# A change to a kernel

A Trainium2 kernel in raw Bass. Each change is traced through the code before it is run; then its result is given, and at the end why.

## The inputs

From the reference program:

~~~python
D_MODEL = 1024
BATCH = 1
SEQ = 1024
DEPTH = 1
GRID_W = 64
CTX_LEN = 256
N_HEADS = 8
N_KV_HEADS = 2
HEAD_DIM = 64
GROUP = N_HEADS // N_KV_HEADS
ATTN_W = N_HEADS * HEAD_DIM
KV_W = N_KV_HEADS * HEAD_DIM
WINDOW = 128
BLOCK = 128
HYENA_W = D_MODEL // 2
HYENA_ORDER = 2
FILTER_BANDS = 16
FILTER_EMB = 1 + 2 * FILTER_BANDS
FILTER_HIDDEN = 64
DECAY_TARGET = 1e-2
FAST_DECAY_PCT = 0.3
SLOW_DECAY_PCT = 1.5
ROPE_BASE = 10000.0
AXIS_ROT = HEAD_DIM // 2
N_EXPERTS = 16
EC_CAPACITY = 2
D_FF = 2048
N_BRANCHES = 2
EPS = 1e-6
NEG = -1e30
OFF_Q = 3 * HYENA_W
OFF_K = OFF_Q + ATTN_W
OFF_V = OFF_K + KV_W
OFF_G = OFF_V + KV_W
IN_W = OFF_G + N_BRANCHES * D_MODEL
kernel_name = 'hybrid_hyena_swa_ec_dit_layer'
~~~

The reference program's inputs, by name, type and shape:

~~~text
x: float32 [1, 1024, 1024]
c: float32 [1, 1024]
ctx: float32 [1, 256, 1024]
c_ctx: float32 [1024]
ada_w: float32 [1, 1024, 6144]
ada_b: float32 [1, 6144]
norm1: float32 [1, 1024]
norm2: float32 [1, 1024]
w_in: float32 [1, 1024, 4352]
conv_w: float32 [1, 3, 1536]
conv_b: float32 [1, 1536]
filt_w1: float32 [1, 33, 64]
filt_b1: float32 [1, 64]
filt_w2: float32 [1, 64, 64]
filt_b2: float32 [1, 64]
filt_w3: float32 [1, 64, 64]
filt_b3: float32 [1, 64]
filt_freq: float32 [1, 64]
filt_out: float32 [1, 64, 2048]
hyena_bias: float32 [1, 2, 512]
q_norm: float32 [1, 64]
k_norm: float32 [1, 64]
attn_sink: float32 [1, 8]
w_branch_a: float32 [1, 512, 1024]
w_branch_b: float32 [1, 512, 1024]
w_out: float32 [1, 1024, 1024]
router: float32 [1, 1024, 16]
w_gate: float32 [1, 16, 1024, 2048]
w_up: float32 [1, 16, 1024, 2048]
w_down: float32 [1, 16, 2048, 1024]
~~~

## The kernel

This version passes the check below. Parts that the changes do not touch are left out, as marked.

~~~python
from contextlib import ExitStack
import numpy as np
import concourse.bass as bass
from concourse import mybir
P = 128
D = 1024
L = 1024
LC = 256
KD = D // P
NT = L // P
NTC = LC // P
NTA = NT + NTC
LA = L + LC
HY = 512
NCH = HY // P
HC = HY // 2
# ... lines 17 to 25 left out
NE = 16
CAP = 2 * L // NE
AFF = 32 + NE
FF = 2048
BANDS = 16
EMB = 1 + 2 * BANDS
FH = 64
# ... lines 33 to 39 left out
GRID_W = 64
NG = NH + NKV
# ... lines 42 to 47 left out
U32 = mybir.dt.uint32
# ... lines 49 to 54 left out
G_UNITS = 2 * D // UW
UNITS = QKV_UNITS + HY_UNITS + G_UNITS
FH2 = FF // D
HU = 4
# ... lines 59 to 64 stand in the diff
def unit_column(u):
    if u < QKV_UNITS:
# ... lines 67 to 70 left out
def shape_constants():
# ... lines 72 to 76 left out
    lo, hi = np.log(1e-2) / 1.5, np.log(1e-2) / 0.3
# ... lines 78 to 80 left out
    row = np.repeat(np.arange(L // GRID_W, dtype=f), GRID_W)
    col = np.tile(np.arange(GRID_W, dtype=f), L // GRID_W)
    inv = (f(10000.0) ** (-np.arange(0, ROT, 2, dtype=f) / f(ROT))).astype(f)
    ang = np.concatenate([row[:, None] * inv, col[:, None] * inv], axis=-1).astype(f)
    fq = np.pi * (2 * np.arange(LQ)[None, :] + 1) / (2 * L)
    angles = [fq * (4 * np.arange(LQ)[:, None] + q) for q in range(4)]
    dft = np.stack([m for a in angles for m in (np.cos(a), np.sin(a))])
# ... lines 88 to 98 stand in the diff
        "rope_sin": np.sin(ang).astype(f),
        "dft": by_partition(np.concatenate([dft, -dft[6:8]])),
        "idft": by_partition(dft.transpose(0, 2, 1)),
    }
def build(nc, A, out):
    root = ExitStack()
    with root:
        taken = []
        def sem(name):
            taken.append(nc.alloc_semaphore(name=name))
            return taken[-1]
# ... lines 110 to 113 left out
        def scope(stack):
            def sb(name, shape, dt=F32):
                return stack.enter_context(nc.sbuf_tensor(name, shape, dt))
            def ps(name, shape, dt=F32):
                return stack.enter_context(nc.psum_tensor(name, shape, dt))
            return sb, ps
        g = {"nc": nc, "sem": sem, "scope": scope, "A": A, "out": out}
        sb, _ = scope(root)
# ... lines 122 to 126 left out
        g["ident"] = sb("ident", [P, P])
# ... lines 128 to 134 left out
        right, filters = ExitStack(), ExitStack()
        g["hid"] = right.enter_context(nc.sbuf_tensor("hid", [H2, L // 2], F32, side="right"))
        with ExitStack() as s12:
# ... lines 138 to 140 left out
            with ExitStack() as s:
# ... lines 142 to 166 left out
                g["tf"] = right.enter_context(nc.sbuf_tensor("dft_in", [P, 10, FC, LQ], F32, side="right"))
# ... lines 168 to 173 left out
        with ExitStack() as s:
# ... lines 175 to 183 left out
            with ExitStack() as below:
                sbw, _ = scope(below)
# ... lines 186 to 191 stand in the diff
            with ExitStack() as below:
                g["mT_hi"], g["mT_lo"] = (below.enter_context(nc.sbuf_tensor(n, [P, KD, L], F32R, side="right"))
# ... lines 194 to 199 stand in the diff
            g["idx"] = sbe("idx", [P, NE], U32)
            g["gate"] = sbe("gate", [P, NE])
            experts(g)
def three(pe, out, a_hi, a_lo, b_hi, b_lo, start, stop):
    pe.matmul(out, a_hi, b_hi, start=start, stop=False)
    pe.matmul(out, a_hi, b_lo, start=False, stop=False)
    return pe.matmul(out, a_lo, b_hi, start=False, stop=stop)
def front(g):
    nc, sem, A = g["nc"], g["sem"], g["A"]
    ident, ones, cols1, cols2, mod = g["ident"], g["ones"], g["cols1"], g["cols2"], g["mod"]
# ... lines 210 to 218 left out
    first, last = {}, {}
    for i, (u, _, _) in enumerate(groups):
        first.setdefault(u, i)
        last[u] = i + 1
# ... lines 223 to 227 left out
    with ExitStack() as s:
        sb, ps = g["scope"](s)
# ... lines 230 to 233 left out
        ssq, root, rstd = (sb(n, [P, NTA, NG]) for n in ("ssq", "q_root", "rstd"))
# ... lines 235 to 238 left out
        with ExitStack() as below:
            sbb, _ = g["scope"](below)
# ... lines 241 to 282 left out
        x_t, h_f, h_f_act, hi_ready, lo_ready = sem("x_t"), sem("h_f"), sem("h_f_act"), sem("h_hi_ready"), sem("h_lo_ready")
# ... lines 284 to 292 left out
        turned, part_hi, part_lo = sem("turned_early"), sem("turned_hi"), sem("turned_lo")
# ... lines 294 to 304 left out
        KEY_TILES = ((NT, NT + 1, 0, 1), (2, 3, 4, 5), (6, 7))
# ... lines 306 to 420 left out
                def high_part(u):
                    act.wait_ge(w_in[u % 2], 16 * (u // 2 + 1))
                    if u >= 2:
                        act.wait_ge(group_done, last[u - 2])
                    act.activation(w_hi[u % 2][:], w[:, u % 2], ACT.Copy).then_inc(w_hi_ready, 1)
# ... lines 426 to 597 left out
                def low_part(i):
                    h, k = GROUPS[i]
                    a, n = tokens(h)
                    dve.wait_ge(hi_ready, i + 1)
                    dve.tensor_tensor(h_lo[:, k, a:a + n], hf[:, i % 3, :n], h_hi[:, k, a:a + n].bitcast(F32),
                                      ALU.subtract).then_inc(lo_ready, 1)
# ... lines 604 to 887 left out
def inverse_root(dve, act_root, step, at, v, root, r, tmp, roots=1):
# ... lines 889 to 900 left out
    nc, sem, A = g["nc"], g["sem"], g["A"]
    ident, qkv = g["ident"], g["qkv"]
# ... lines 903 to 905 left out
        sb, ps = g["scope"](s)
# ... lines 907 to 921 left out
        p_q, p_w, p_c, p_o = (ps(n, [P, 512]) for n in ("p_turned", "p_window", "p_context", "p_o"))
# ... lines 923 to 933 left out
        def first_column(n):
            return 512 - P * len(blocks(n))
# ... lines 936 to 1093 left out
                def fill(count):
                    for _ in range(count):
                        pe.matmul(p_c[:], ident[:], qkv[:, 0, 0:512], start=True, stop=True)
# ... lines 1097 to 1197 left out
def class_sum(pe, out, table, x, c, first=True, last=True):
    for h in range(FC):
        mm = pe.matmul(out, table[:, h, P * c:P * c + P], x[:, h], start=first and h == 0, stop=last and h == FC - 1)
    return mm
def spectra(g, KS, ti):
    nc, sem, A = g["nc"], g["sem"], g["A"]
# ... lines 1204 to 1206 left out
        sb, ps = g["scope"](s)
# ... lines 1208 to 1211 left out
        pj = ps("p_k", [P, 4, 2, 512])
# ... lines 1213 to 1348 left out
    nc, sem, A = g["nc"], g["sem"], g["A"]
    ident, ya, tf = g["ident"], g["ya"], g["tf"]
# ... lines 1351 to 1353 left out
        sb, ps = g["scope"](s)
# ... lines 1355 to 1359 left out
        gate = sb("gate_in", [P, 2, L])
# ... lines 1361 to 1363 left out
        pj = ps("p_j", [P, 2, 512])
        p_b = ps("p_branch", [P, 2, 512])
# ... lines 1366 to 1371 left out
        step, spec_ready = sem("wave_step"), sem("spec_ready")
# ... lines 1373 to 1598 left out
def merge(g):
    nc, sem, A = g["nc"], g["sem"], g["A"]
    ident, mod, A2, ring = g["ident"], g["mod"], g["A2"], g["ring"]
# ... lines 1602 to 1607 left out
    with ExitStack() as s:
        sb, ps = g["scope"](s)
        sb("merge_inputs", [P, 3, NCH, D])
        with ExitStack() as below:
            x_parts = g["scope"](below)[0]("x_parts", [P, NCH, 512], F32R)
        x_new = sb("x_new", [P, XB, D])
        second = slice(512, L)
        ya_lo = [g["ya_r"][:, c, second] for c in range(NCH)]
        yb_lo = [g["yb_r"][:, c, second] for c in range(NCH)]
        ya_hi = [x_parts[:, c] for c in range(NCH)]
        yb_hi = [g["late_r"][:, 0], g["late_r"][:, 1], g["yb_r"][:, 2, 0:512], g["yb_r"][:, 3, 0:512]]
        step = sb("m_step", [P, D])
# ... lines 1620 to 1625 stand in the diff
        ss, rt, rs, tmp = (sb(n, [P, NT]) for n in ("ss2", "rt2", "rs2", "tmp2"))
        parts = sb("ss2_parts", [P, 2, NT])
        router = sb("router_w", [P, KD, NE])
        scaled, shift = sb("router_scaled", [P, KD, NE]), sb("router_shift", [P, NE])
# ... lines 1630 to 1635 stand in the diff
        mb_in = [sem(f"mb_in{i}") for i in range(2)]
        xr_in = [sem(f"xr_in{i}") for i in range(XB)]
# ... lines 1638 to 1643 left out
        v_step, rt_ready, xn_ready = sem("v2_step"), sem("rt2_ready"), sem("xn2_ready")
        h_ready = sem("h2_ready")
# ... lines 1646 to 1652 stand in the diff
        NO = KD
        jobs = [("m", i) for i in range(M)]
# ... lines 1655 to 1663 left out
        def half(n):
            return slice(512 * n, 512 * n + 512)
# ... lines 1666 to 1671 stand in the diff
                for i in range(M):
                    if i >= 2:
# ... lines 1674 to 1677 left out
                    if h == 0:
                        sp.dma_start(mb[:, i % 2], g["mb_dram"][P * j:P * j + P, :]).then_inc(mb_in[i % 2], 16)
# ... lines 1680 to 1685 stand in the diff
                        sp.wait_ge(x_stored[t % XB], 16 * (t // XB))
                        sp.wait_ge(xn_ready, t - XB + 1)
                        sp.wait_ge(job, n_job[("h", t - XB)])
                    sp.dma_start(x_new[:, t % XB], A["x"][0, P * t:P * t + P, :]).then_inc(xr_in[t % XB], 16)
# ... lines 1690 to 1702 left out
            def _(pe):
                def project(t, n):
# ... lines 1705 to 1710 left out
                    for k in range(KD):
                        if t == 0 and n == 0 and k in (0, 6, 7):
                            pe.wait_ge(wo_low, max(k + 1, 6))
                        at = slice(P * t, P * t + P)
# ... lines 1715 to 1718 left out
                for kind, t in jobs:
# ... lines 1720 to 1755 left out
                    else:
# ... lines 1757 to 1764 left out
                        for k in range(KD):
                            if k % 4 == 0:
                                pe.wait_ge(h_ready, 2 * t + k // 4 + 1)
                            mm = pe.matmul(logit_bank(t), h2[:, t % 2, k, :], scaled[:, k, :],
# ... lines 1769 to 1777 stand in the diff
                    act.activation(wo_hi[:, k, half(n)], wo[:, k, half(n)], ACT.Copy).then_inc(wo_high, 1)
                act.wait_ge(g["merge_in"], 48)
                for y, y_hi in ((ya, ya_hi), (yb, yb_hi)):
                    for c in range(NCH):
                        act.activation(y_hi[c], y[:, c, second], ACT.Copy).then_inc(y_high, 1)
                for i in range(M):
                    h, j = divmod(i, KD)
                    if i < KD:
                        for w, w_hi in ((wa, wa_hi), (wb, wb_hi)):
                            act.activation(w_hi[i], w[:, :, P * i:P * i + P], ACT.Copy).then_inc(w_high, 1)
# ... lines 1788 to 1796 left out
                    act.activation(mT_hi[:, j, half(h)], ta[:, i % 2], ACT.Copy).then_inc(mt_hi, 1)
                for k in range(NO):
                    out_high(k, 1)
                def square(t, n):
# ... lines 1801 to 1803 left out
                    act.activation(junk[:, half(n)], x_new[:, t % XB, half(n)], ACT.Square,
                                   accum_out=parts[:, n, t:t + 1]).then_inc(sq_ready, 1)
                def root(t):
                    act.wait_ge(v_step, 7 * t + 2)
                    act.activation(rt[:, t:t + 1], ss[:, t:t + 1], ACT.Sqrt).then_inc(rt_ready, 1)
                def turned(t, n):
# ... lines 1810 to 1829 left out
                turned(NT - 1, 0)
                square(NT - 1, 1)
                root(NT - 1)
                turned(NT - 1, 1)
# ... lines 1834 to 1843 stand in the diff
                    column = slice(P * j, P * j + P)
                    pool.wait_ge(w_high, n + 1)
# ... lines 1846 to 1850 left out
            def _(dve):
                def out_low(k, n):
                    dve.wait_ge(wo_high, NO * n + k + 1)
                    dve.tensor_tensor(wo_lo[:, k, half(n)], wo[:, k, half(n)], wo_hi[:, k, half(n)].bitcast(F32),
                                      ALU.subtract).then_inc(wo_low, 1)
                def gated(i):
# ... lines 1857 to 1866 left out
                    second = mb[:, i % 2] if i < KD else b[:, 1]
# ... lines 1868 to 1907 left out
                def normed_rows(t):
                    dve.wait_ge(xnew_ready, 2 * t + 2)
                    if t >= 2:
                        dve.wait_ge(xn_stored[t % 2], 16 * (t // 2))
                    dve.tensor_scalar(xn[:, t % 2, :], x_new[:, t % XB, :], rs[:, t:t + 1], None, ALU.mult)\
                       .then_inc(xn_ready, 1)
# ... lines 1914 to 1933 left out
                dve.wait_ge(lg_ready, NT)
                dve.tensor_reduce(mxl[:], lg[:], AX, ALU.max).then_inc(sm_step, 1)
# ... lines 1936 to 1941 stand in the diff
                dve.reciprocal(sm[:], sm[:]).then_inc(sm_step, 1)
                dve.wait_ge(sm_step, 4)
                dve.wait_ge(aff_zero, 1)
                for h in range(2):
                    tiles = slice(h * NT // 2, (h + 1) * NT // 2)
# ... lines 1947 to 1955 stand in the diff
        w = g["A"]["w_gate"] if q < HU else g["A"]["w_up"]
        rows, columns = slice(256 * (q % HU), 256 * (q % HU) + 256), slice(D * c, D * c + D)
    else:
        j = i - GU
        w, rows, columns = g["A"]["w_down"], slice(256 * j, 256 * j + 256), slice(0, D)
    src = w[0][bass.ds(e, 1), rows, columns].rearrange("e (k p) n -> p (e k) n", p=P)
    sp.dma_start(g["ring"][:, i % RAW].rearrange("p (k n) -> p k n", k=2), src).then_inc(g["raw_in"][i % RAW], 16)
def experts(g):
    nc, sem, A = g["nc"], g["sem"], g["A"]
    aff = g["affT"]
    ident, A2, mod, g2row = g["ident"], g["A2"], g["mod"], g["g2row"]
# ... lines 1967 to 1999 stand in the diff
        pool_passed = sem("pool_passed")
        def each_expert(eng, body, first=True, last=True):
            body(0, True, False)
            with eng.Fori(1, NE - 1) as e:
                body(e, False, False)
            body(NE - 1, False, True)
        with nc.Block() as block:
            @block.sync
            def _(sp):
                def body(e, first, last):
# ... lines 2010 to 2017 stand in the diff
            def _(pool):
                pool.memset(mirror[:], 0.0).then_inc(mirror_zero, 1)
                pool.wait_ge(mirror_zero, 1)
                pool.affine_select(out=mirror[:], in_=mirror[:], compare_op=ALU.not_equal, fill=1.0, base=1 - P,
                                   pattern=[[1, P]], channel_multiplier=1).then_inc(mirror_ready, 1)
                def gather(e):
                    pool.wait_ge(idx_ready, e + 1)
                    pool.sem_inc(pool_passed, 1)
                    pool.indirect_dma_start(out=xe[:], out_offset=None, in_=g["xn2_dram"][:, :],
                                            in_offset=bass.IndirectOffsetOnAxis(ap=idx_e[:, 0:1], axis=0))\
                        .then_inc(gathered, 16)
# ... lines 2029 to 2034 left out
                def body(e, first, last):
# ... lines 2036 to 2039 left out
                    pool.wait_ge(yo_ready, e + 1)
# ... lines 2041 to 2044 left out
                    pool.wait_ge(yo_ready, e + 2)
# ... lines 2046 to 2050 left out
                pool.wait_ge(added, 16 * NE + 16)
            @block.scalar
            def _(act):
                def high_part(e, i, before=None):
                    act.wait_ge(raw_in[i % RAW], 16 * (EU // RAW * e + i // RAW + 1))
                    if not before:
                        act.wait_ge(unit_done, EU * e + i - PARTS + 1)
                    act.activation(r_hi[:, i % PARTS], ring[:, i % RAW], ACT.Copy).then_inc(hi_ready, 1)
                def turn_x(e, q, n, bank):
                    act.wait_ge(turn, n + 1)
                    for k in range(4):
                        ins = act.activation(xf[:, q, k, :], p_t[:, bank, P * k:P * k + P], ACT.Identity,
                                             bias=mod[:, 24 + 4 * q + k, 0:1], scale=A2[:, 4 * q + k:4 * q + k + 1])
                    ins.then_inc(turn_f, 1)
                    act.wait_ge(turn_f, 2 * e + q + 1)
# ... lines 2066 to 2073 stand in the diff
                            if not (first and c == 0):
                                act.wait_ge(turn, turns(e, 1) if c else turns(e, 3) - TURNS)
                            act.activation(au[:], p_a[:], ACT.Silu).then_inc(silu_ready, 1)
                        if i in TURN_AT:
                            q = TURN_AT[i]
                            if q >= 4:
                                if not last:
                                    turn_x(e + 1, q - 4, turns(e, q) - 1, q % 2)
                                continue
# ... lines 2083 to 2124 stand in the diff
                        if i in TURN_AT:
                            q = TURN_AT[i]
                            n = turns(e, q)
                            if q >= 4:
# ... lines 2129 to 2138 stand in the diff
                                half = slice(512 * h, 512 * h + 512) if last else h
                                dve.wait_ge(unit_done, EU * e + EU - 1 + h if last else EU * e + EU)
# ... lines 2141 to 2177 stand in the diff
                def turn_x(e, q, n, bank):
                    if q == 0:
                        pe.wait_ge(gathered, 16 * (e + 1))
                    if not (isinstance(n, int) and n < 2):
                        pe.wait_ge(turn_lo, n - 1)
                    for k in range(4):
                        mm = pe.transpose(p_t[:, bank, P * k:P * k + P], xe[:, P * (4 * q + k):P * (4 * q + k) + P],
                                          ident[:])
                    mm.then_inc(turn, 1)
                def turn_a(e, q, n):
                    pe.wait_ge(au_ready, FH2 * e + q // 2 + 1)
                    pe.wait_ge(turn_lo, n - 1)
                    for k in range(4):
                        mm = pe.transpose(p_t[:, q % 2, P * k:P * k + P], au[:, q % 2, P * k:P * k + P], ident[:])
# ... lines 2192 to 2204 stand in the diff
                                pe.wait_ge(au_ready, FH2 * e + c)
                            for k in range(2):
# ... lines 2207 to 2214 stand in the diff
                                pe.wait_ge(turn_lo, turns(e, (i - GU) // 2))
                                pe.wait_ge(lo_ready, EU * e + EU)
                            for k in range(4):
                                kk, slot = FF // P - 4 + k, (EU - 2 + k // 2) % PARTS
                                at = slice(D * (k % 2) + 512 * h, D * (k % 2) + 512 * h + 512)
                                mm = three(pe, p_y[:, 512 * h:512 * h + 512], a_hi[:, kk, :], a_lo[:, kk, :],
# ... lines 2221 to 2228 stand in the diff
                                kk = 2 * j + k
                                for h in range(2):
                                    at = slice(D * k + 512 * h, D * k + 512 * h + 512)
# ... lines 2232 to 2237 stand in the diff
                            if q < 4:
# ... lines 2239 to 2261 stand in the diff
def turns(e, q):
    return TURNS * e + q + 3
# ... lines 2264 to 2266 left out
def kernel(**inputs):
# ... lines 2268 to 2272 left out
    A = {n[3:]: nc.dram_tensor(n, a.shape, mybir.dt.from_np(a.dtype), kind="ExternalInput").ap()
# ... lines 2274 to 2278 left out
~~~

## The check

Each version is built for the chip and then run in the instruction-level simulator with its race detector on. The run must end, and the outputs must be finite and agree with the reference within bounds. A version can fail by a data race, a semaphore race, a deadlock, NaN or inf, wrong values, a read of memory that it has not written, or a refusal by the build. The simulator fills memory that was never written with NaN and refuses most reads of bytes that still belong to an earlier tile.

## Change 1, to the kernel above

~~~diff
--- before.py
+++ after.py
@@ -59,6 +59,7 @@
 GU = 2 * HU * FH2
 EU = GU + FF // 256
 RAW, PARTS = 12, 4
+NATIVE = 12
 AHEAD = 3
 TURNS = 6
 TURN_AT = {8: 0, 9: 1, 16: 2, 17: 3, 19: 4, 20: 5}
@@ -88,11 +89,16 @@
     def by_partition(m):
         return np.ascontiguousarray(m.reshape(len(m), LQ // P, P, LQ).transpose(2, 0, 1, 3).reshape(P, -1)).astype(f)
     sel = np.zeros((NH, GRP, P), f)
+    numbers = np.zeros((P, 2 * P + 2 * NT), f)
+    numbers[:, :P] = np.arange(P)[None, :]
+    numbers[:, P:2 * P] = np.arange(P)[None, :] >= np.arange(P)[:, None]
+    numbers[:, 2 * P::2] = P * np.arange(NT)[None, :] + np.arange(P)[:, None]
     for j in range(GRP):
         for kv in range(NKV):
             sel[NKV * j + kv, j, HD * kv:HD * kv + HD] = 1.0
     return {
         "sel": sel.reshape(NH, -1),
+        "numbers": numbers,
         "feat": np.ascontiguousarray(feat[order].T),
         "decay": np.ascontiguousarray((decay[order] / f(L)).reshape(NT, P, HY).transpose(1, 0, 2).reshape(P, -1)),
         "rope_cos": np.cos(ang).astype(f),
@@ -186,6 +192,10 @@
                 g["yb"], g["wa"], g["wb"] = (sbw(n, [P, NCH, D]) for n in ("yb_in", "w_a", "w_b"))
             hyena(g, right, filters)
             with ExitStack() as below:
+                g["first_index"] = below.enter_context(nc.sbuf_tensor("first_index", [P, 1], U32, side="right"))
+            pad = root.enter_context(nc.sbuf_tensor("right_pad", [P, 104], F32, side="right"))
+            g["first_gate"] = pad[:, 0:1]
+            with ExitStack() as below:
                 g["late_r"] = below.enter_context(nc.sbuf_tensor("late_parts", [P, 2, L // 2], F32R, side="right"))
             g["late"] = root.enter_context(nc.sbuf_tensor("late", [P, L], F32, side="right"))
             g["affT"] = g["late"][0:AFF, 0:L // 2]
@@ -194,6 +204,7 @@
                                           for n in ("mT_hi", "mT_lo"))
             g["ring"] = root.enter_context(nc.sbuf_tensor("ring", [P, RAW, 2048], F32, side="right"))
             g["raw_in"] = [sem(f"raw_in{i}") for i in range(RAW)]
+            g["idx_ready"] = sem("idx_ready")
             merge(g)
         with ExitStack() as s:
             sbe, _ = scope(s)
@@ -1620,6 +1631,8 @@
         mb = step[:].rearrange("p (b n) -> p b n", b=2)
         xn = sb("x_normed", [P, 2, D])
         gates = xn[:].rearrange("p b (v n) -> p b v n", v=2)
+        with ExitStack() as below:
+            above = g["scope"](below)[0]("above", [P, 4 * KD * P], BF16)
         h2 = sb("h2", [P, 2, KD, P])
         ta, tb = (h2[:, i].rearrange("p k n -> p (k n)").rearrange("p (b n) -> p b n", b=2) for i in range(2))
         junk = g["late"]
@@ -1630,6 +1643,12 @@
         lg, ex = sb("lg", [P, NT, NE]), sb("ex", [P, NT, NE])
         aff = sb("aff", [P, NT // 2, AFF])
         mxl, sm = sb("mxl", [P, NT]), sb("sml", [P, NT])
+        numbers = sb("numbers_in", [P, 2 * P + 2 * NT])
+        slots, later = numbers[:, 0:P], numbers[:, P:2 * P]
+        pairs = numbers[:, 2 * P:].rearrange("p (t v) -> p t v", v=2)
+        counts = sb("counts", [P, 3, NT])
+        minus = sb("minus", [P, 2], BF16)
+        chosen = step[:].rearrange("p (t n) -> p t n", n=P)
         pj = ps("p_m", [P, 4, 2, 512])
         o_in, r_in = sem("wo_in"), sem("router_in")
         gates_in = [sem(f"gates_in{i}") for i in range(2)]
@@ -1646,7 +1665,10 @@
         scaled_ready, shift_ready, lg_ready = sem("router_scaled"), sem("router_shift"), sem("lg_ready")
         sm_step, exp_done = sem("sm_step"), sem("ex_ready")
         aff_zero = sem("aff_zero")
-        aff_t = sem("aff_t")
+        aff_t, aff_copied = sem("aff_t"), sem("aff_copied")
+        numbers_in, minus_ready, row_spread = sem("numbers_in"), sem("minus_ready"), sem("row_spread")
+        above_ready, counted, below_counted = sem("above_ready"), sem("counted"), sem("below_counted")
+        pairs_ready, chosen_ready, picked = sem("pairs_ready"), sem("chosen_ready"), sem("picked")
         x_stored = g["x_stored"] = [sem(f"x_stored{i}") for i in range(XB)]
         xn_stored = g["xn_stored"] = [sem(f"xn_stored{i}") for i in range(2)]
         M = 2 * KD
@@ -1666,6 +1688,14 @@
         shift_bank = pj[:, 3, 1, NT * NE:NT * NE + NE]
         def logit_bank(t):
             return pj[:, 3, t % 2, NE * t:NE * t + NE]
+        row = pj[:, 0].rearrange("p a n -> p (a n)")
+        below_bank, pick_bank = pj[:, 1, 0, 0:NT - 1], pj[:, 1, 1, 0:2]
+        def first_column(t):
+            at = 32 * (t // (NT // 2))
+            return aff[:, t % (NT // 2), at:at + 1]
+        def above_tile(t):
+            at = P * (t * (t - 1) // 2)
+            return above[:, at:at + P * (t + 1)]
         with nc.Block() as block:
             @block.sync
             def _(sp):
@@ -1680,6 +1710,7 @@
                     if i == 1:
                         sp.dma_start(wo, A["w_out"][0].rearrange("(c p) n -> p c n", p=P)).then_inc(o_in, 16)
                         sp.dma_start(router[:], A["router"][0].rearrange("(c p) n -> p c n", p=P)).then_inc(r_in, 16)
+                        sp.dma_start(numbers[:], A["numbers"]).then_inc(numbers_in, 16)
                 sp.wait_ge(job, M)
                 for t in range(NT):
                     if t >= XB:
@@ -1769,9 +1800,24 @@
                                            start=k == 0, stop=k == KD - 1)
                     mm.then_inc(job, 1)
                 pe.wait_ge(sm_step, 6)
+                for t in range(NT):
+                    pe.transpose(row[:, P * t:P * t + P], first_column(t).broadcast_to([P, P]), ident[:])\
+                      .then_inc(row_spread, 1)
                 for t in range(NT // 2):
                     mm = pe.transpose(pj[0:AFF, 2, 0, P * t:P * t + P], aff[:, t, :], ident[:])
                 mm.then_inc(aff_t, 1)
+                pe.wait_ge(minus_ready, 1)
+                for t in range(1, NT):
+                    pe.wait_ge(above_ready, t + 1)
+                    for n in range(t):
+                        mm = pe.matmul(below_bank[:, n:n + 1], above_tile(t)[:, P * n:P * n + P], minus[:, 0:1],
+                                       start=t == 1 and n == 0, stop=t == NT - 1)
+                mm.then_inc(below_counted, 1)
+                pe.wait_ge(pairs_ready, 2)
+                for t in range(NT):
+                    pe.wait_ge(chosen_ready, t + 1)
+                    mm = pe.matmul(pick_bank, chosen[:, t], pairs[:, t], start=t == 0, stop=t == NT - 1)
+                mm.then_inc(picked, 1)
             @block.scalar
             def _(act):
                 def out_high(k, n):
@@ -1834,10 +1880,14 @@
                 act.wait_ge(sm_step, 2)
                 act.activation(ex[:], lg[:], ACT.Exp).then_inc(exp_done, 1)
                 store(NT - 1)
+                act.wait_ge(aff_t, 1)
+                act.activation(g["affT"], pj[0:AFF, 2, 0], ACT.Copy).then_inc(aff_copied, 1)
+                act.wait_ge(aff_copied, 1)
                 act.wait_ge(xn_stored[0], 16 * (NT // 2))
             @block.gpsimd
             def _(pool):
                 pool.memset(aff[:], 0.0).then_inc(aff_zero, 1)
+                pool.memset(minus[:], -1.0).then_inc(minus_ready, 1)
                 for n in range(2 * KD):
                     j, br = divmod(n, 2)
                     w, w_hi, w_lo = ((wa, wa_hi, wa_lo), (wb, wb_hi, wb_lo))[br]
@@ -1936,6 +1986,7 @@
                 dve.wait_ge(sm_step, 1)
                 dve.tensor_tensor(lg[:], lg[:], mxl[:].unsqueeze(2).broadcast_to([P, NT, NE]), ALU.subtract)\
                    .then_inc(sm_step, 1)
+                normed_rows(NT - 1)
                 dve.wait_ge(exp_done, 1)
                 dve.tensor_reduce(sm[:], ex[:], AX, ALU.add).then_inc(sm_step, 1)
                 dve.wait_ge(sm_step, 3)
@@ -1947,9 +1998,31 @@
                     dve.tensor_tensor(aff[:, :, 32 * h:32 * h + NE], ex[:, tiles],
                                       sm[:, tiles].unsqueeze(2).broadcast_to([P, NT // 2, NE]), ALU.mult)\
                        .then_inc(sm_step, 1)
-                normed_rows(NT - 1)
-                dve.wait_ge(aff_t, 1)
-                dve.tensor_copy(g["affT"], pj[0:AFF, 2, 0])
+                dve.wait_ge(sm_step, 6)
+                dve.wait_ge(numbers_in, 16)
+                for h in range(2):
+                    tiles = slice(h * NT // 2, (h + 1) * NT // 2)
+                    dve.tensor_copy(pairs[:, tiles, 1:2], aff[:, :, 32 * h:32 * h + 1]).then_inc(pairs_ready, 1)
+                for t in range(NT):
+                    dve.wait_ge(row_spread, 4 * (t // 4) + 4)
+                    dve.tensor_scalar(above_tile(t), row[:, 0:P * (t + 1)], first_column(t), 0.0, ALU.is_ge, ALU.add,
+                                      accum_out=counts[:, 0, t:t + 1]).then_inc(above_ready, 1)
+                    dve.scalar_tensor_tensor(out=step[:, 0:P], in0=row[:, P * t:P * t + P], scalar=first_column(t),
+                                             in1=later, op0=ALU.is_equal, op1=ALU.mult,
+                                             accum_out=counts[:, 1, t:t + 1]).then_inc(counted, 1)
+                dve.wait_ge(above_ready, NT)
+                dve.wait_ge(counted, NT)
+                dve.tensor_tensor(counts[:, 2], counts[:, 0], counts[:, 1], ALU.subtract).then_inc(counted, 1)
+                dve.wait_ge(below_counted, 1)
+                dve.wait_ge(counted, NT + 1)
+                dve.tensor_tensor(counts[:, 2, 0:NT - 1], counts[:, 2, 0:NT - 1], below_bank, ALU.add).then_inc(counted, 1)
+                dve.wait_ge(counted, NT + 2)
+                for t in range(NT):
+                    dve.tensor_scalar(chosen[:, t], slots, counts[:, 2, t:t + 1], float(P * (NT - 1 - t)),
+                                      ALU.subtract, ALU.is_equal).then_inc(chosen_ready, 1)
+                dve.wait_ge(picked, 1)
+                dve.tensor_copy(g["first_index"][:], pick_bank[:, 0:1]).then_inc(g["idx_ready"], 1)
+                dve.tensor_copy(g["first_gate"], pick_bank[:, 1:2])
 def load_unit(sp, g, e, i):
     if i < GU:
         c, q = divmod(i, 2 * HU)
@@ -1967,33 +2040,34 @@
     idx, gate, ring, raw_in = g["idx"], g["gate"], g["ring"], g["raw_in"]
     with ExitStack() as s:
         sb, ps = g["scope"](s)
-        r_hi, r_lo = sb("r_hi", [P, PARTS, 2048], F32R), sb("r_lo", [P, PARTS, 2048], F32R)
-        xf = sb("xf", [P, 2, 4, P])
-        x_hi, x_lo = sb("x_hi", [P, KD, P], F32R), sb("x_lo", [P, KD, P], F32R)
-        au = sb("au", [P, 2, 512])
+        r_hi = sb("r_hi", [P, PARTS, 2048], F32R)
         with ExitStack() as below:
             sbb, _ = g["scope"](below)
-            sbb("last_rows", [P, D])
+            sbb("r_lo_before", [P, PARTS - 1, 2048])
             vals, rows = sbb("vals", [AFF, CAP]), sbb("idx_rows", [AFF, CAP], U32)
             idx_f = sbb("idx_f", [AFF, CAP])
             mirror = sbb("mirror", [P, P])
             lists = sbb("lists", [P, 2, AFF])
             later, apart = sbb("later", [P, NE]), sbb("apart", [P, NE])
+        r_lo = sb("r_lo", [P, PARTS, 2048], F32R)
+        xf = sb("xf", [P, 2, 4, P])
+        x_hi, x_lo = sb("x_hi", [P, KD, P], F32R), sb("x_lo", [P, KD, P], F32R)
+        au = sb("au", [P, 2, 512])
         a_hi, a_lo = sb("a_hi", [P, FF // P, P], F32R), sb("a_lo", [P, FF // P, P], F32R)
         xe, yo = g["g1row"], g["late"]
-        idx_e = sb("idx_e", [P, 1], U32)
+        idx_e = g["first_index"]
         idx_s = sb("idx_s", [P, 2], U32)
         gate_e = sb("gate_e", [P, 1])
         p_a = ps("p_a", [P, 2, 512])
         p_b = ps("p_b", [P, 2, 512])
         p_y = ps("p_y2", [P, D])
         p_t = ps("p_t2", [P, 2, 512])
-        p_c = p_t
+        p_c = p_y[:].rearrange("p (b n) -> p b n", b=2)
         best, found, gone = sem("best"), sem("found"), sem("gone")
         as_float, turned, kept = sem("as_float"), sem("turned"), sem("kept")
         mirror_zero, mirror_ready, lists_ready, mirrored = sem("mirror_zero"), sem("mirror_ready"), sem("lists"), sem("mirrored")
         hi_ready, lo_ready, unit_done = sem("hi_ready"), sem("lo_ready"), sem("unit_done")
-        idx_ready, gathered, gate_ready = sem("idx_ready"), sem("gathered"), sem("gate_ready")
+        idx_ready, gathered, gate_ready = g["idx_ready"], sem("gathered"), sem("gate_ready")
         turn, turn_f, turn_hi, turn_lo = sem("turn"), sem("turn_f"), sem("turn_hi"), sem("turn_lo")
         silu_ready, au_ready = sem("silu_ready"), sem("au_ready")
         yo_ready, added = sem("yo_ready"), sem("added")
@@ -2010,8 +2084,10 @@
                     for i in range(EU):
                         if first and i < 4:
                             continue
-                        if not (first and i < RAW):
-                            sp.wait_ge(lo_ready, EU * e + i - RAW + 1)
+                        if first and i >= RAW:
+                            sp.wait_ge(unit_done, i - RAW + 1)
+                        if not first:
+                            sp.wait_ge(lo_ready, EU * e + i - RAW + 1 - NATIVE)
                         load_unit(sp, g, e, i)
                 each_expert(sp, body)
             @block.gpsimd
@@ -2066,8 +2142,8 @@
                     act.activation(x_hi[:, 4 * q:4 * q + 4, :], xf[:, q], ACT.Copy).then_inc(turn_hi, 1)
                 def body(e, first, last):
                     for i in range(EU):
-                        if not (last and i + AHEAD >= EU):
-                            high_part(e, i + AHEAD, first and i + AHEAD < PARTS)
+                        if not (last and i + AHEAD >= EU or first and i + AHEAD < NATIVE):
+                            high_part(e, i + AHEAD, first and i + AHEAD < NATIVE + PARTS)
                         if i < GU and i % (2 * HU) == HU:
                             c = i // (2 * HU)
                             act.wait_ge(unit_done, EU * e + i)
@@ -2083,42 +2159,46 @@
                             act.wait_ge(turn, turns(e, q))
                             act.activation(a_hi[:, 4 * q:4 * q + 4, :].rearrange("p k m -> p (k m)"), p_t[:, q % 2],
                                            ACT.Copy).then_inc(turn_hi, 1)
-                for i in range(AHEAD):
-                    high_part(0, i, True)
                 for q in range(2):
                     turn_x(0, q, q, q)
                 each_expert(act, body)
             @block.vector
             def _(dve):
                 def low_part(e, i):
-                    dve.wait_ge(hi_ready, EU * e + i + 1)
+                    dve.wait_ge(hi_ready, EU * e + i + 1 - NATIVE)
                     dve.tensor_tensor(r_lo[:, i % PARTS], ring[:, i % RAW], r_hi[:, i % PARTS].bitcast(F32),
                                       ALU.subtract).then_inc(lo_ready, 1)
-                def take_index(e, first):
-                    if not first:
-                        dve.wait_ge(gathered, 16 * e)
+                def take_index(e):
+                    dve.wait_ge(gathered, 16 * e)
                     dve.tensor_copy(idx_e[:, 0:1], idx[:, bass.ds(e, 1)]).then_inc(idx_ready, 1)
                 def turn_x(q, n):
                     dve.wait_ge(turn_hi, n + 1)
                     dve.tensor_tensor(x_lo[:, 4 * q:4 * q + 4, :], xf[:, q], x_hi[:, 4 * q:4 * q + 4, :].bitcast(F32),
                                       ALU.subtract).then_inc(turn_lo, 1)
+                def product_of_halves(e, c, i):
+                    dve.wait_ge(silu_ready, FH2 * e + c + 1)
+                    dve.wait_ge(unit_done, EU * e + i + 1)
+                    dve.tensor_tensor(au[:], au[:], p_b[:], ALU.mult).then_inc(au_ready, 1)
+                def activations_low(e, q):
+                    dve.wait_ge(turn_hi, turns(e, q))
+                    dve.tensor_tensor(a_lo[:, 4 * q:4 * q + 4, :].rearrange("p k m -> p (k m)"), p_t[:, q % 2],
+                                      a_hi[:, 4 * q:4 * q + 4, :].rearrange("p k m -> p (k m)").bitcast(F32),
+                                      ALU.subtract).then_inc(turn_lo, 1)
                 def body(e, first, last):
-                    for i in range(EU):
+                    for i in range(NATIVE if first else 0, EU):
                         if i < GU and i % (2 * HU) == 2 * HU - 1:
-                            c = i // (2 * HU)
-                            dve.wait_ge(silu_ready, FH2 * e + c + 1)
-                            dve.wait_ge(unit_done, EU * e + i + 1)
-                            dve.tensor_tensor(au[:], au[:], p_b[:], ALU.mult).then_inc(au_ready, 1)
+                            product_of_halves(e, i // (2 * HU), i)
                         if not (last and i + AHEAD >= EU):
                             low_part(e, i + AHEAD)
                         if i == 0 and not last:
-                            take_index(e + 1, False)
+                            take_index(e + 1)
                         if i == EU // 2:
                             if not first:
                                 dve.wait_ge(yo_ready, e)
                                 dve.wait_ge(added, 16 * e)
-                            dve.tensor_copy(gate_e[:, 0:1], gate[:, bass.ds(e, 1)]).then_inc(gate_ready, 1)
-                            if not last:
+                            dve.tensor_copy(gate_e[:, 0:1], g["first_gate"] if first else gate[:, bass.ds(e, 1)])\
+                               .then_inc(gate_ready, 1)
+                            if not (first or last):
                                 dve.tensor_copy(idx_s[:, 0:1], idx[:, bass.ds(e, 1)])
                             for h in range(2 if last else 0):
                                 dve.tensor_scalar(idx_s[:, h:h + 1], idx[:, bass.ds(e, 1)], 2, h, ALU.mult, ALU.add)
@@ -2129,10 +2209,7 @@
                                 if not last:
                                     turn_x(q - 4, n - 1)
                                 continue
-                            dve.wait_ge(turn_hi, n)
-                            dve.tensor_tensor(a_lo[:, 4 * q:4 * q + 4, :].rearrange("p k m -> p (k m)"), p_t[:, q % 2],
-                                              a_hi[:, 4 * q:4 * q + 4, :].rearrange("p k m -> p (k m)").bitcast(F32),
-                                              ALU.subtract).then_inc(turn_lo, 1)
+                            activations_low(e, q)
                         if i == EU - 1:
                             dve.wait_ge(gate_ready, e + 1)
                             for h in range(2) if last else (slice(0, D),):
@@ -2141,37 +2218,54 @@
                                 dve.scalar_tensor_tensor(out=yo[:, half], in0=p_y[:, half], scalar=gate_e[:, 0:1],
                                                          in1=g2row[:, half], op0=ALU.mult, op1=ALU.mult)\
                                    .then_inc(yo_ready, 1)
-                for r in range(CAP // 8):
-                    at = slice(8 * r, 8 * r + 8)
-                    if r:
-                        dve.wait_ge(gone, r)
-                    dve.max(vals[:, at], aff).then_inc(best, 1)
-                    dve.wait_ge(best, r + 1)
-                    dve.max_index(rows[:, at], vals[:, at], aff).then_inc(found, 1)
-                    dve.wait_ge(found, r + 1)
-                    if r < CAP // 8 - 1:
-                        dve.match_replace(aff, vals[:, at], aff, -1.0).then_inc(gone, 1)
-                dve.tensor_copy(idx_f[:], rows[:]).then_inc(as_float, 1)
-                dve.wait_ge(turned, 1)
-                dve.tensor_copy(lists[:], p_c[:, 0].rearrange("p (v n) -> p v n", v=2)[:, :, 0:AFF]).then_inc(lists_ready, 1)
-                dve.wait_ge(mirrored, 1)
-                first = [lists[:, v, 0:NE] for v in range(2)]
-                second = [p_c[:, 1, NE * v:NE * v + NE] for v in range(2)]
-                dve.tensor_tensor(later[:], second[0], first[0], ALU.is_gt).then_inc(kept, 1)
-                dve.scalar_tensor_tensor(out=apart[:], in0=second[1], scalar=float(L // 2), in1=first[1],
-                                         op0=ALU.add, op1=ALU.subtract).then_inc(kept, 1)
-                dve.wait_ge(kept, 2)
-                dve.tensor_tensor(apart[:], apart[:], later[:], ALU.mult).then_inc(kept, 1)
-                dve.wait_ge(kept, 3)
-                dve.tensor_tensor(g["idx"][:], first[1], apart[:], ALU.add).then_inc(kept, 1)
-                dve.tensor_tensor(g["gate"][:], second[0], first[0], ALU.max).then_inc(kept, 1)
-                dve.wait_ge(kept, 5)
-                take_index(0, True)
-                dve.wait_ge(gathered, 16)
-                for i in range(AHEAD):
-                    low_part(0, i)
-                    if i < 2:
-                        turn_x(i, i)
+                def choose(a, b):
+                    for r in range(a, b):
+                        at = slice(8 * r, 8 * r + 8)
+                        if r:
+                            dve.wait_ge(gone, r)
+                        dve.max(vals[:, at], aff).then_inc(best, 1)
+                        dve.wait_ge(best, r + 1)
+                        dve.max_index(rows[:, at], vals[:, at], aff).then_inc(found, 1)
+                        dve.wait_ge(found, r + 1)
+                        if r < CAP // 8 - 1:
+                            dve.match_replace(aff, vals[:, at], aff, -1.0).then_inc(gone, 1)
+                def copy_lists():
+                    dve.wait_ge(turned, 1)
+                    dve.tensor_copy(lists[:], p_c[:, 0].rearrange("p (v n) -> p v n", v=2)[:, :, 0:AFF])\
+                       .then_inc(lists_ready, 1)
+                def merge_lists():
+                    dve.wait_ge(mirrored, 1)
+                    first = [lists[:, v, 0:NE] for v in range(2)]
+                    second = [p_c[:, 1, NE * v:NE * v + NE] for v in range(2)]
+                    dve.tensor_tensor(later[:], second[0], first[0], ALU.is_gt).then_inc(kept, 1)
+                    dve.scalar_tensor_tensor(out=apart[:], in0=second[1], scalar=float(L // 2), in1=first[1],
+                                             op0=ALU.add, op1=ALU.subtract).then_inc(kept, 1)
+                    dve.wait_ge(kept, 2)
+                    dve.tensor_tensor(apart[:], apart[:], later[:], ALU.mult).then_inc(kept, 1)
+                    dve.wait_ge(kept, 3)
+                    dve.tensor_tensor(g["idx"][:], first[1], apart[:], ALU.add).then_inc(kept, 1)
+                    dve.tensor_tensor(g["gate"][:], second[0], first[0], ALU.max).then_inc(kept, 1)
+                    dve.wait_ge(kept, 5)
+                def first_half_of_first():
+                    for i in range(2 * HU - 1, NATIVE):
+                        if i == 2 * HU - 1:
+                            product_of_halves(0, 0, i)
+                            choose(CAP // 8 - 2, CAP // 8)
+                            dve.tensor_copy(idx_f[:], rows[:]).then_inc(as_float, 1)
+                        if i + AHEAD >= NATIVE:
+                            low_part(0, i + AHEAD)
+                        if i == NATIVE - 2:
+                            copy_lists()
+                        if i in TURN_AT:
+                            activations_low(0, TURN_AT[i])
+                    merge_lists()
+                    take_index(1)
+                dve.tensor_copy(idx_s[:, 0:1], idx_e[:, 0:1])
+                choose(0, 4)
+                for q in range(2):
+                    turn_x(q, q)
+                choose(4, CAP // 8 - 2)
+                first_half_of_first()
                 each_expert(dve, body)
             @block.tensor
             def _(pe):
@@ -2192,13 +2286,22 @@
                     mm.then_inc(turn, 1)
                 def body(e, first, last):
                     for i in range(EU):
-                        pe.wait_ge(lo_ready, EU * e + i + 1)
-                        hi, lo = r_hi[:, i % PARTS], r_lo[:, i % PARTS]
+                        native = first and i < NATIVE
+                        if native:
+                            pe.wait_ge(raw_in[i], 16)
+                        else:
+                            pe.wait_ge(lo_ready, EU * e + i + 1 - NATIVE)
+                        hi, lo, whole = r_hi[:, i % PARTS], r_lo[:, i % PARTS], ring[:, i % RAW]
                         if i < GU:
                             c, q = divmod(i, 2 * HU)
                             out = p_a if q < HU else p_b
                             if i in (0, HU // 2):
-                                pe.wait_ge(turn_lo, turns_before(e) - (i == 0))
+                                if first:
+                                    pe.wait_ge(turn_f, 1 + (i > 0))
+                                else:
+                                    pe.wait_ge(turn_lo, turns_before(e) - (i == 0))
+                            if first and i == NATIVE:
+                                pe.wait_ge(turn_lo, turns_before(e))
                             if q == 0 and not (first and c == 0):
                                 pe.wait_ge(silu_ready, FH2 * e + c)
                             if q == HU and not (first and c == 0):
@@ -2207,8 +2310,12 @@
                                 kk = 2 * (q % HU) + k
                                 for h in range(2):
                                     at = slice(D * k + 512 * h, D * k + 512 * h + 512)
-                                    mm = three(pe, out[:, h], x_hi[:, kk, :], x_lo[:, kk, :], hi[:, at], lo[:, at],
-                                               kk == 0, kk == KD - 1)
+                                    if native:
+                                        mm = pe.matmul(out[:, h], xf[:, kk // 4, kk % 4, :], whole[:, at],
+                                                       start=kk == 0, stop=kk == KD - 1)
+                                    else:
+                                        mm = three(pe, out[:, h], x_hi[:, kk, :], x_lo[:, kk, :], hi[:, at], lo[:, at],
+                                                   kk == 0, kk == KD - 1)
                         elif last and i >= EU - 2:
                             h = i - EU + 2
                             if h == 0:
@@ -2221,8 +2328,11 @@
                                            r_hi[:, slot, at], r_lo[:, slot, at], False, kk == FF // P - 1)
                         else:
                             j = i - GU
-                            if j == 0 and not first:
-                                pe.wait_ge(yo_ready, e)
+                            if j == 0:
+                                if first:
+                                    pe.wait_ge(idx_ready, 2)
+                                else:
+                                    pe.wait_ge(yo_ready, e)
                             if j % 2 == 0:
                                 pe.wait_ge(turn_lo, turns(e, j // 2))
                             for k in range(2):
@@ -2232,6 +2342,10 @@
                                     mm = three(pe, p_y[:, 512 * h:512 * h + 512], a_hi[:, kk, :], a_lo[:, kk, :],
                                                hi[:, at], lo[:, at], kk == 0, kk == FF // P - 1)
                         mm.then_inc(unit_done, 1)
+                        if first and i == NATIVE - 2:
+                            turn_lists()
+                        if first and i == NATIVE - 1:
+                            mirror_lists()
                         if i in TURN_AT:
                             q = TURN_AT[i]
                             n = turns(e, q) - 1
@@ -2239,23 +2353,23 @@
                                 turn_a(e, q, n)
                             elif not last:
                                 turn_x(e + 1, q - 4, n, q % 2)
+                def turn_lists():
+                    pe.wait_ge(as_float, 1)
+                    pe.transpose(p_c[:, 0, 0:AFF], vals[:], ident[0:AFF, 0:AFF])
+                    pe.transpose(p_c[:, 0, 256:256 + AFF], idx_f[:], ident[0:AFF, 0:AFF]).then_inc(turned, 1)
+                def mirror_lists():
+                    pe.wait_ge(mirror_ready, 1)
+                    pe.wait_ge(lists_ready, 1)
+                    pe.matmul(p_c[:, 1, 0:2 * NE].rearrange("p (v n) -> p v n", v=2), mirror[:], lists[:, :, 32:AFF],
+                              start=True, stop=True).then_inc(mirrored, 1)
                 def fill(count):
                     for _ in range(count):
-                        pe.matmul(p_y[:, 0:512], r_hi[:, 0, 0:P], r_hi[:, 0, 512:1024], start=True, stop=True)
-                pe.wait_ge(hi_ready, 1)
-                pe.wait_ge(found, CAP // 8 - 1)
-                fill(5)
-                pe.wait_ge(as_float, 1)
-                pe.transpose(p_c[:, 0, 0:AFF], vals[:], ident[0:AFF, 0:AFF])
-                pe.transpose(p_c[:, 0, 256:256 + AFF], idx_f[:], ident[0:AFF, 0:AFF]).then_inc(turned, 1)
-                pe.wait_ge(mirror_ready, 1)
-                pe.wait_ge(lists_ready, 1)
-                pe.matmul(p_c[:, 1, 0:2 * NE].rearrange("p (v n) -> p v n", v=2), mirror[:], lists[:, :, 32:AFF],
-                          start=True, stop=True).then_inc(mirrored, 1)
-                fill(13)
+                        pe.matmul(p_y[:, 0:512], ident[:], ring[:, 0, 0:512], start=True, stop=True)
+                pe.wait_ge(raw_in[0], 16)
+                fill(8)
                 for q in range(2):
                     turn_x(0, q, q, q)
-                fill(7)
+                fill(2)
                 each_expert(pe, body)
 def turns_before(e):
     return TURNS * e + 2
~~~

### Trace

1. Hunks in order:
   - `NATIVE = 12`.
   - The `numbers` constant, [128, 272].
   - `first_index` and `right_pad` on the right side, and `idx_ready` created before `merge`.
   - `merge`: `above` (bf16) allocated before `h2` in a closed scope, `numbers_in`, `counts`, `minus`, `chosen` over `step`, and new semaphores. `row` takes banks 0 and 1, `below_bank` bank 2, `pick_bank` bank 3.
   - PE spreads and counts. ACT now copies `affT`. Pool sets `minus`. `normed_rows(NT - 1)` moves earlier. DVE ranks expert 0.
   - `experts`: list buffers under `r_lo`, `p_c` over `p_y`. `idx_e` is `first_index`.
   - SP, ACT, DVE and PE counts shift by `NATIVE`. Units 0 to 11 of expert 0 run as plain fp32 matmuls. `choose` is split up. PE list work moves after units 10 and 11.

2. Does `above` fit, and do its tiles collide? It holds 4·8·128 = 4096 bf16 = 8192 bytes, the same as `h2` (2·8·128·4). Tile t starts at 128·t(t-1)/2 and is 128(t+1) wide. Tile 1 is 0..256, tile 2 is 128..512, tile 7 is 2688..3712. PE reads only the first 128·t columns of tile t, and tile t+1 starts exactly after them. The DVE overwrite touches only the diagonal block that PE never reads. Old `h2` readers finished before `lg_ready` reached 8. No collision.

3. Is the rank right? `counts[:, 0, t]` counts tokens of tiles 0..t with score at least one's own, and `counts[:, 1, t]` removes self and later equals in the tile. `below_bank` adds minus the number of later tokens not above. Adding `P * (NT - 1 - t)` gives the zero-based rank, and `is_equal` places it. For t = 7 the offset is 0. `pairs` carries index 128t+p and gate. The values agree with a descending order.

4. Banks and bits: the only `start` in `below_bank` is at t=1, n=0. The Trainium skill's PSUM page says this clears the bank's bits, and later columns with clear bits overwrite and then accumulate. Column 6 first appears at t=7 and overwrites. DVE reads bank 0 after `row_spread` 4 while PE writes bank 1; tiles 4 to 7 wait for 8. ACT reads bank 4 after `aff_t`, while PE is in banks 2 and 3. The DVE read of bank 2 follows `below_counted`. `counted` runs 8, 9, 10, matching its three waits.

5. Does `right_pad` destroy `first_index`? Both are taken from the right edge. The index is 4 bytes and the pad is 416 bytes, with `first_gate` at its far end. The two written words lie apart, and later right-side buffers lie beyond the pad. Whether the left-side list buffers meet an unfinished x store depends on omitted allocations and waits, so nothing is concluded there.

6. Constants: GU = 2·4·2 = 16, EU = 16+8 = 24. Ring reuse for expert 0: unit 12 waits `unit_done` 1, unit 23 waits 12; the previous tenants are native units 0 to 11. For e=1, i=0 the wait is `lo_ready` 24+0-12+1-12 = 1, the low part of unit 12. These match.

7. ACT: `high_part` starts with unit 12 at i=9, raw count 32, no slot wait for 12 to 15; unit 16 waits `unit_done` 13. The DVE wait for unit 12 is `hi_ready` 1. PE waits `lo_ready` 1 for unit 12. The shift of 12 is consistent in these places.

8. Lists: they sit after 24576 bytes of `r_lo_before`, thus in slot 3 of `r_lo`. Slot 3 is first written by `low_part(0, 15)`, after `merge_lists`. PE turns lists after unit 10 on `as_float`, DVE copies at its i=10, and PE mirrors after unit 11 on `lists_ready`. `p_y` is reused at unit 16 after `idx_ready` 2, given by `take_index(1)` after `merge_lists`. No cycle: DVE's `low_part(0, 14)` needs only `hi_ready` 3, which has no PE wait beyond loads freed by `unit_done` 3.

9. Native operands: `xf` is F32 and `ring` is F32. PE waits `turn_f` 1 at unit 0 and 2 at unit 2. ACT rewrites `xf` only after PE's `turn` behind unit 19. The first three-part unit, 12, waits `turn_lo` 2. The p_b group of c=1 is entirely units 12 to 15, so no group mixes forms unsafely.

10. Have all `lo_ready` waits moved by 12? SP: `lo_ready, EU * e + i - RAW + 1 - NATIVE`. PE general: `EU * e + i + 1 - NATIVE`. The last expert's branch, `elif last and i >= EU - 2`, keeps, between two hunks and hence unchanged, `pe.wait_ge(lo_ready, EU * e + EU)`. With e=15 this asks for 360+24 = 384.

11. How many increments exist? `lo_ready` is incremented only in `low_part`. Before the loop `first_half_of_first` calls it for units 12, 13, 14: 3. Expert 0's body, i = 12..23, gives units 15..26: 12. The fourteen middle experts give 24 each: 336. The last, i = 0..20, gives 21. The total is 3+12+336+21 = 372, or 384-12. `turn_lo` is a different semaphore. Formerly the total was 3+24+336+21 = 384, exactly the wait.

12. Can another branch skip it? It sits under `h == 0`, reached at i = 22 of `body(NE - 1, False, True)`, which always runs. The general wait there is 360+22+1-12 = 371, which is met; the next wait, 384, is above the final 372. PE stops, `unit_done` stays at 382, and DVE's `unit_done, EU * e + EU - 1 + h` wait of 383 also stops, so `yo_ready` and the Pool's final `added` wait never complete.

13. Weighing: the ranking, aliasing and shifted waits examined close. The unshifted PE wait is certain on every schedule and leaves the last expert's closing products unstarted. The forecast is a hang in expert 15 at unit 22, with PE waiting for `lo_ready` 384 against a maximum of 372.

Verdict before the run: it deadlocks (chance of passing: 3 in 100).

### Result

The version failed with a data race.

~~~text
RaceCondition: Single-core race (core 0)
WRITE(above) without proper synchronization with prior op WRITE(above) which is DVE instruction #1059, but this WRITE is only synchronized with DVE instructions through #1056.
Prior Instruction I-9167 : DVE TensorScalarPtr wait:S[row_spread]>=4 out=[dt.bfloat16@above_set:[[4096, 128], [1, 128]], dt.float32@counts_set:[[24, 128], [1, 1]]] in=[dt.float32@p_m_set:[[4096, 128], [1, 128]], dt.float32@aff_set:[[192, 128], [1, 1]], 0] op0=AluOpType.is_ge reverse0=False op1=AluOpType.add reverse1=False apply_transpose=False is_tensor_scalar_addr=False is_scalar_tensor_tensor=False is_tensor_tensor_scan=False negate_second_output=False  update:S[above_ready]++1
Current Instruction I-9170 : DVE TensorScalarPtr wait:S[row_spread]>=4 out=[dt.bfloat16@above_set:[[4096, 128], [1, 256]], dt.float32@counts_set+1:[[24, 128], [1, 1]]] in=[dt.float32@p_m_set:[[4096, 128], [1, 256]], dt.float32@aff_set+48:[[192, 128], [1, 1]], 0] op0=AluOpType.is_ge reverse0=False op1=AluOpType.add reverse1=False apply_transpose=False is_tensor_scalar_addr=False is_scalar_tensor_tensor=False is_tensor_tensor_scan=False negate_second_output=False  update:S[above_ready]++1
~~~

## Trying a fix

The message names two DVE writes of above: I-9167 (#1059, 128 columns, tile 0) and I-9170 (256 columns, tile 1). Both start at column 0; I-9170 is ordered only through #1056. above_tile makes each tile start on its predecessor's last 128 columns, and only row_spread is awaited between them. The change's scalar_tensor_tensor repeats the slip, writing step[:, 0:P] for every t. From tile 1 on, DVE must wait for above_ready t and counted t; the overlapping layout fits above in h2's bytes, so waits are the smaller repair. Separately, steps 10 to 12 hold: PE's last wait still asks lo_ready 384, while low_part gives 3+12+336+21 = 372. It needs minus NATIVE.

~~~diff
--- before.py
+++ after.py
@@ -2005,4 +2005,7 @@
                     dve.tensor_copy(pairs[:, tiles, 1:2], aff[:, :, 32 * h:32 * h + 1]).then_inc(pairs_ready, 1)
                 for t in range(NT):
+                    if t:
+                        dve.wait_ge(above_ready, t)
+                        dve.wait_ge(counted, t)
                     dve.wait_ge(row_spread, 4 * (t // 4) + 4)
                     dve.tensor_scalar(above_tile(t), row[:, 0:P * (t + 1)], first_column(t), 0.0, ALU.is_ge, ALU.add,
@@ -2321,5 +2324,5 @@
                             if h == 0:
                                 pe.wait_ge(turn_lo, turns(e, (i - GU) // 2))
-                                pe.wait_ge(lo_ready, EU * e + EU)
+                                pe.wait_ge(lo_ready, EU * e + EU - NATIVE)
                             for k in range(4):
                                 kk, slot = FF // P - 4 + k, (EU - 2 + k // 2) % PARTS
~~~

Before tile t, exactly t increments of above_ready and of counted have been issued by earlier DVE instructions, so both waits are met without PE and order both repeated writes. The last PE wait becomes 372, the exact total. No space is added. The remaining risk is a fault hidden behind the early stop: reuse of step, the list buffers or right_pad, whose neighbours are partly left out, or the values of the ranking. The printed counts agree, so a pass is likelier. Chance of passing: 77 in 100.

The patched version stopped with an error in the simulator.

~~~text
RuntimeError: I-8378: start=False matmul into p_m outside an open accumulation group in that PSUM bank (none started, already stopped, or the data belongs to another group): missing start=True?
~~~

### A second try, on top of the first

The run shows no race on above and stops elsewhere, at a fault that the first one hid. I-8378 is a start=False matmul into p_m with no open group. The below_bank loop fits: its only start=True is t == 1, n == 0, on one column, yet six more columns enter with start=False, column 1 first at t = 2. At t = 7, stop=True also ends the group at n = 0, while n = 1 to 6 follow with start=False. The message names neither t nor n, so which of the two fired is likely, not settled. Moving only the stop would leave the first. With n outside, every column gets its own complete group, as logit_bank does per token tile. Starts keep finished data, and above retains every block PE reads. pick_bank is one proper group.

~~~diff
--- before.py
+++ after.py
@@ -1808,9 +1808,10 @@
                 mm.then_inc(aff_t, 1)
                 pe.wait_ge(minus_ready, 1)
-                for t in range(1, NT):
-                    pe.wait_ge(above_ready, t + 1)
-                    for n in range(t):
+                for n in range(NT - 1):
+                    for t in range(n + 1, NT):
+                        if n == 0:
+                            pe.wait_ge(above_ready, t + 1)
                         mm = pe.matmul(below_bank[:, n:n + 1], above_tile(t)[:, P * n:P * n + P], minus[:, 0:1],
-                                       start=t == 1 and n == 0, stop=t == NT - 1)
+                                       start=t == n + 1, stop=t == NT - 1)
                 mm.then_inc(below_counted, 1)
                 pe.wait_ge(pairs_ready, 2)
~~~

The same 28 products are summed, now as seven closed groups one after another, so no start=False falls outside a group and no start clears bits still in use. Column 0 awaits above_ready 2 to 8, which covers the later columns, and DVE's tile writes do not wait for these products, so no cycle arises. Still untested are the placement of expert 0, the reuse of step and of the list buffers, and the native units; a further hidden fault there is the main risk. Chance of passing: 77 in 100.

The patched version passed the check.

The pass bears out the waits, the count of 372 and the closed groups together; neither `counted` nor the count was tested alone, and nothing ran on a chip. Both faults are cured with more order than needed: `counted` t already covers `above_ready` t, and columns 1 to 6 now wait for tile 7. That overlap is given up. "Moving only the stop would leave the first" treats the missing starts as a fault of their own. By the message's words the group belongs to the bank, and a later column whose bits are clear can join while it is open, so moving the stop alone should have been enough.

## Why change 1 failed

The first message shows the rule for the DVE: two of its writes that overlap need a completion wait or an explicit drain between them, and queue order does not supply it. The change brought in both `above` with its packed slices and the ranking loop that writes `step[:, 0:P]` once per tile.

The second rule is the simulator's: here a `start=False` product needs a group that is still open in its bank. The Trainium skill's PSUM page lets one start serve several columns, since clear bits overwrite. So trn2 allows the missing starts, and `stop=t == NT - 1`, true at n = 0 while six columns remained, breaks the simulator's rule. The patch changed the starts and the stop together and the message names no column, so the runs do not separate the two. The page also says that the closing flag has no observable effect on trn2, so that one alone would not change values there.

Harm on a chip from the race is unsettled. Tile t+1 needs the later value of the doubly written block. The Trainium skill's VectorE page measures stale same-engine reads, removed by one intervening DVE op, and one stands here. Those measurements are of a read after a write, while here a write follows a write, so they do not decide the case.

The trace in hindsight. Step 2 went wrong. It wrote down "Tile 1 is 0..256" and the overwritten diagonal block, then asked only whether PE reads those bytes and closed with "No collision". It assumed that two DVE writes need no wait between them, although the DVE awaits `above_ready` only after the loop. No step visited the repeated output `out=step[:, 0:P]`, which has the same shape of fault.

Step 4 was right that later columns overwrite and then accumulate, but it looked only at `start` and the bits. It never asked on which product `stop` first becomes true.

Steps 10 to 12 are sound, and the patched version removes that fault with `EU * e + EU - NATIVE`, which is 372 at e = 15. Step 8 gave an incomplete reason for its true "No cycle": before `high_part` reaches unit 14 at i=11, ACT also waits on PE at i=4 (`unit_done` 4) and at i=8 and 9 (`turn` 3 and 4). None of these needs `low_part(0, 14)`, so there is still no cycle.

Step 13 counted the aliasing among the parts that close, which is false for `above`, and forecast only the hang. That stall lies in the last expert, while the race and the closed group are in `merge`, which runs before `experts`. The hang itself was never reached by a run.

To carry over. When a loop on the DVE writes packed or scratch slices, compute each slice's range against the previous trip's range as well as against other engines' readers. If they overlap, look for a wait between the two writes on the completion of the earlier one, or on a completion that comes only after it, as `counted` does here. When several columns share one accumulation group, check that only the last product issued in it carries the stop.
